# A change to a kernel

A Trainium2 kernel in raw Bass. Each change is traced through the code before it is run; then its result is given, and at the end why.

## The inputs

From the reference program:

~~~python
D_MODEL = 1024
BATCH = 1
SEQ = 512
DEPTH = 1
MIX_WIDTH = D_MODEL
POOL_WIDTH = D_MODEL // 4
POOL_WINDOWS = (2, 4, 8, 16)
POOL_GROUP = POOL_WIDTH // len(POOL_WINDOWS)
HEAD_DIM = 64
ATTN_WIDTH = MIX_WIDTH - POOL_WIDTH
N_HEADS = ATTN_WIDTH // HEAD_DIM
DILATED_CONFIGS = ((128, 1), (512, 4), (2048, 16))
BLOCK = 128
ROPE_THETA = 10000.0
IN_WIDTH = POOL_WIDTH + 3 * ATTN_WIDTH
_FF_RAW = -(-8 * D_MODEL // 3)
D_FF = ((_FF_RAW + 255) // 256) * 256
EPS = 1e-6
CHUNK = 64
Q_BLOCK = 128
H_DIFF = 4
H_FOX = 6
H_CHUNK = 6
N_PREV_CHUNKS = 8
REL_CLIP = 128
D_FF_2 = 2816
CONV_WIDTH = 3
PLE_DIM = 256
NEG_INF = -1e30
W_DIFF = H_DIFF * HEAD_DIM
W_FOX = H_FOX * HEAD_DIM
W_CHUNK = H_CHUNK * HEAD_DIM
MIX_WIDTH_2 = W_DIFF + W_FOX + W_CHUNK
IN_SIZES = (W_DIFF,) * 5 + (W_FOX,) * 3 + (H_FOX,) + (W_CHUNK,) * 3
IN_COLS = sum(IN_SIZES)
IN_SPLITS = tuple(int(c) for c in np.cumsum(IN_SIZES)[:-1])
_drawn_inputs = setup_inputs
def setup_inputs(seed=0):
    out = dict(first_inputs(seed))
    for name, value in second_inputs(seed + 1).items():
        if name != "x":
            out[name + "_2"] = value
    return out
def setup_inputs(seed=0):
    import zlib
    import numpy as np
    out = dict(_drawn_inputs(seed))
    spreads = {}
    factors = {'qk_gain_2': 3.888,
     'lam_params_2': 8.0,
     'subln_gain_2': 5.3,
     'rel_bias_2': 8.0,
     'conv_b_2': 6.306,
     'ln_ple_2': 38.568,
     'ln_ffn_2': 3.699}
    for name, (base, spread) in spreads.items():
        noise = np.random.default_rng([zlib.crc32(name.encode()), seed]).standard_normal(out[name].shape)
        drawn = base * np.exp(spread * noise) if base else spread * noise
        out[name] = __import__('jax').numpy.asarray(drawn.astype(out[name].dtype))
    for name, factor in factors.items():
        out[name] = (out[name] * factor).astype(out[name].dtype)
    return out
~~~

## The kernel

This version passes the check below. Parts that the changes do not touch are left out, as marked.

~~~python
from contextlib import ExitStack
import numpy as np
import concourse.bass as bass
from concourse import mybir
P = 128
S = 512
T = S // P
D = 1024
KB = D // P
FF = 2816
MT = FF // P
HD = 64
# ... lines 13 to 34 left out
PAIRS = 6
NPROB = 4
FALLING = (3, 2, 1, 0)
POOL_PARTS = 4
OUT_ORDER = ((1, 2, 0, 3), (1, 2, 3, 0))
ATTENDED = ("qkv", "d", "fox", "chk")
# ... lines 41 to 57 left out
    first = [("post", 0), ("pre", 0), ("post", 1), ("pre", 1), ("hook", 0)]
# ... lines 59 to 63 left out
def columns(chunk):
    kind = chunk[0]
# ... lines 66 to 73 left out
    base = FOX if kind == "fox" else CHK
    return [(base + 384 * j + P * chunk[1], P) for j in range(3)] + ([(FOX_GATE, 6)] if chunk == ("fox", 0) else [])
GATE_LOADS = 4
GATE_PIECES = [(c, t, 0, 512) for c in range(2) for t in range(T)][:-1] + [(1, T - 1, 0, 256), (1, T - 1, 256, 256)]
def width(chunk):
    return sum(w for _, w in columns(chunk))
def maps_of(chunk):
    kind, i = chunk
    return {"qkv": 0, "d": 0, "fox": 8, "chk": 14}[kind] + 2 * i, {"qkv": 0, "d": 0, "fox": 8, "chk": 14}[kind] + 2 * i + 1
def units_of(chunk):
    a, b = maps_of(chunk)
# ... lines 85 to 98 stand in the diff
        "split", "exp", "proj", "poolproj", "values", "square", "early rows", "zeros", "N", "N2", "mix",
        "split_lo", "out", "mixT", "T", "T2", "early sum", "S", "E", "PV", "PVd", "decay", "poolmix",
        "od_square", "combine", "table", "mask", "widen", "mean", "pool_d", "decay_ln", "decay_log", "decay_abs", "lam_sum",
        "lam_exp", "lam", "sum", "rows", "turn", "copy", "split_rest", "out_rows"))}
    def __init__(self, early):
        self.at, self.early = {}, early
    def rank(self, step):
        early = step[0] in ("rows", "sum") and step[1] in self.early
        return self.RANK["early " + step[0] if early else step[0]]
    def add(self, n, *steps):
        self.at.setdefault(n, []).extend(steps)
    def in_order(self):
        self.pos = {}
        for n in sorted(self.at):
            for i, s in enumerate(self.at[n]):
                self.pos[s] = n + 0.02 * self.rank(s) + 1e-5 * i
        return sorted(self.pos, key=self.pos.get)
def mixer_plan(chunks, units, diff_maps, tables, outs, late):
    b = int(diff_maps > 0)
# ... lines 118 to 124 stand in the diff
    for k, chunk in enumerate(chunks):
        first[k] = n
        if k == 0 and diff_maps:
            for i, tile in enumerate(FIRST_TILES):
                slots.add(n + i, ("proj", 0) + tile)
            n, loads = n + 2 * T, 2
            for i in range(2):
                slots.add(n - 2, ("split", 2, i))
            for i in range(2):
                slots.add(n - 2, ("split_lo", 2, i))
# ... lines 135 to 151 left out
    for k, chunk in enumerate(chunks):
        kind = chunk[0]
# ... lines 154 to 162 left out
        for t in range(T):
            n = first[k] + T + t
            if kind in ("qkv", "fox", "chk"):
                slots.add(n + 0, ("values", k, t))
            if normed:
                slots.add(n, ("square", k, t))
                slots.add(n + 0, ("sum", k, t))
            slots.add(n + {"d": 2, "fox": 1, "chk": 1}.get(kind, 0), ("rows", k, t))
        if chunk == ("fox", 0):
            slots.add(n + 2, ("decay_abs",))
            slots.add(n + 3, ("decay_ln",), ("decay_log",))
# ... lines 174 to 180 stand in the diff
            ready[maps_of(chunk)[0] // 2] = keys + (4 if chunk == ("fox", 0) else 2)
    at = -1
    for n, (m, t) in enumerate(units):
        at = max(at + 1, ready[m // 2])
        slots.add(at, ("S", m, t))
# ... lines 186 to 192 stand in the diff
                slots.add(at + 0 + (6 if diff_maps or m == units[-1][0] else 7 if m == units[-1][0] - 4 else 5), ("PV", m))
        else:
            slots.add(at + 1, ("exp", m, t))
        if m < diff_maps and m % 2:
            slots.add(at + 1, ("N2", m // 2, t))
            slots.add(at + 2, ("mix", m // 2, t))
            slots.add(at + (4, 5)[b], ("T2", m // 2, t))
# ... lines 200 to 206 stand in the diff
        slots.add(end, ("split", loads + 1, j))
        if diff_maps:
            slots.add(end, ("split_lo", loads + 1, j))
        else:
            slots.add(end + 1 + j, ("split_rest", loads + 1, j))
    if diff_maps:
        slots.add(end, ("split_rest", loads + 1, 1))
    for i, n in enumerate(outs):
        slots.add(end + n, ("out", i // 2, i % 2))
    steps = slots.in_order()
    pos = slots.pos
# ... lines 218 to 226 stand in the diff
    chunks = [("qkv", p) for p in range(PAIRS)]
    chunks.append(("pool",))
    units = sum([units_of(c) for c in chunks if c[0] in ATTENDED], [])
    late = [(("out", 0, 2), ("poolmix", 1)), (("out", 0, 3), None), (("out", 1, 2), None), (("out", 1, 3), None)]
    return chunks, units, mixer_plan(chunks, units, 0, {}, (0, 2, 4, 6), late)
def block2_plan():
    chunks = [("fox", i) for i in range(3)] + [("chk", i) for i in range(3)] + [("d", h) for h in range(4)] + [("dv",)]
    units = sum([units_of(c) for c in chunks if c[0] in ATTENDED], [])
    tables = {}
# ... lines 236 to 244 left out
        self.of, self.n = {}, dict(base)
# ... lines 246 to 260 left out
def two_blocks_kernel(nc, A, out):
# ... lines 262 to 291 left out
    for b, (cnt, steps, chunks, units, c0, norm) in enumerate(((n1, steps1, chunks1, units1, 0, 0),
                                                               (n2, steps2, chunks2, units2, C_MIX2, 2))):
        m = Mixer()
        m.b, m.cnt, m.steps, m.chunks, m.c0, m.norm = b, cnt, steps, chunks, c0, norm
        m.c_out = (C_OUT1, C_OUT2)[b]
        m.orders = (orders1, orders2)[b]
# ... lines 298 to 302 left out
        for k, chunk in enumerate(chunks):
            for half in range(1 if chunk[0] == "pool" else 2):
                m.load_at[k, half] = len(m.loads)
                m.loads.append((k, KH * half, KB if chunk[0] == "pool" else KH))
                last = ("poolproj", k, 1, POOL_PARTS - 1) if chunk[0] == "pool" else ("proj", k, half, T - 1)
# ... lines 308 to 326 left out
        for key, u in m.unit.items():
# ... lines 328 to 338 left out
        m.bank, m.returned, given = {}, {}, []
# ... lines 340 to 348 left out
        m.first_rows = cnt.of["out", 0, T - 1]["product"] + 1 - m.g_out
# ... lines 350 to 357 left out
        first = (C_UP1, C_UP2)[b]
# ... lines 359 to 366 left out
        earlier = [j for j, at_ in mx.ring_at.items() if at_ == mx.ring_at[k] - 2]
# ... lines 368 to 379 left out
        first = (9, 7, 4, 0)[t]
        return slice(first, first + t + 1)
    with ExitStack() as ctx:
        def sb(name, shape, dt=F32):
            return ctx.enter_context(nc.sbuf_tensor(name, shape, dt))
        def sem(name):
            return ctx.enter_context(nc.semaphore(name))
        x = sb("x", [P, T, D])
        h_hi = sb("h_hi", [P, KB, S], F32R)
        h_lo = sb("h_lo", [P, KB, S], F32R)
# ... lines 390 to 392 left out
        ident = sb("ident", [P, P])
# ... lines 394 to 397 left out
        x_rs = sb("x_rs", [P, 5 * T])
# ... lines 399 to 417 left out
        ps = ctx.enter_context(nc.psum_tensor("ps", [P, 8, 512], F32))
        def at(name, kib, shape, dt=F32):
# ... lines 420 to 425 left out
        h_tok = at("h_tok", 68, [P, 2, D])
# ... lines 427 to 450 left out
        mixT = at("mixT", 0, [P, KB, S])
# ... lines 452 to 461 left out
        pool_d = at("pool_d", 36, [P, 2, S])
# ... lines 463 to 480 left out
        gain_spread = sem("gain_spread")
# ... lines 482 to 488 left out
        raw_in = [sem("raw_in0"), sem("raw_in1")]
        hi_done = sem("hi_done")
        lo_done = sem("lo_done")
        products_done = sem("products_done")
        constants_set = sem("constants_set")
        y_squared = sem("y_squared")
        y_rstd = sem("y_rstd")
        x_added = sem("x_added")
        y_gained = sem("y_gained")
# ... lines 498 to 503 stand in the diff
        half_lo = sem("half_lo")
        h_tok_done = sem("h_tok_done")
        h_turned = sem("h_turned")
        h_hi_done = sem("h_hi_done")
        h_lo_done = sem("h_lo_done")
        pool_chain = sem("pool_chain")
        dve_chain = sem("dve_chain")
        bank_read = sem("bank_read")
# ... lines 512 to 678 left out
        def values(mx, k, t):
# ... lines 680 to 683 left out
        def turn_scale(mx, g, rows):
            if mx.b == 0:
                return 1.0 if g else 0.125
            return gcol[rows, g:g + 1]
        def head_rows(j):
            return slice(HD * j, HD * j + HD), slice(HD * (1 - j), HD * (1 - j) + HD)
        def source_rows(src, j):
            at_ = 2 * OUT_ORDER[src[1]][j] if isinstance(src, tuple) else 2 * j
            return (src[0] if isinstance(src, tuple) else src)[:, bass.ds(at_, RB), :]
# ... lines 693 to 698 stand in the diff
            pairs = (n - 1 - start) // 2
            assert n - start - 2 * pairs == 2 or pairs == 0 and n - start == 2
            if pairs > 1:
                with eng.Fori(0, pairs) as i:
                    for s in range(2):
                        chunk(2 * i + (start + s), start + s)
        block = ctx.enter_context(nc.Block())
        @block.sync
        def _(sp):
            def load(c, slot, src, rows=False, first=False):
# ... lines 709 to 714 left out
            def rows(w):
# ... lines 716 to 731 left out
            def mixed_pairs(w, c0):
# ... lines 733 to 742 left out
                with sp.Fori(1, N_MIXED) as q:
                    for half, (sem_, value) in enumerate(((gate_w_sums, 4 * q), (gate_w_lo, gate_pieces_done(q - 1, 2)))):
# ... lines 745 to 825 left out
        def _(pool):
# ... lines 827 to 842 left out
            def norm(b, post, hooks=()):
                for kind, t in norm_steps(b):
# ... lines 845 to 848 left out
                    elif kind == "pre":
                        pool.wait_ge(x_squared, n + 1)
                        rstd(x_rs[:, n:n + 1], x_ss[:, n:n + 1]).then_inc(x_rstd, 1)
# ... lines 852 to 863 left out
            def mixer(mx):
                own_n, own_d = mx.cnt.of[mx.steps[0]]["N"], 0
                for s in mx.orders["pool"]:
# ... lines 867 to 886 left out
                    elif kind == "N2":
# ... lines 888 to 890 left out
                        pool.wait_ge(second_rden, of["N2"] + 1)
                        pool.tensor_scalar(ratio, ratio, den_d[:, col:col + 1], lam[:, 2:3], ALU.mult, ALU.mult)\
                            .then_inc(ratio_done, 1)
                    elif kind == "N":
                        u, kn = mx.unit[s[1:]], P * (s[2] + 1)
                        pool.wait_ge(rden_done, of["N"] + 1)
# ... lines 897 to 899 left out
                    elif kind == "table":
                        i = s[1]
                        last = max(mx.unit[m, 0] for m in range(20) if table_of_map(m) == i - 2)
                        pool.wait_ge(biased, last + 1)
                        table = A["rel_table"][:, i, :] if i < 6 else A["alibi"][:, i - 6, :]
                        pool.dma_start(tables[:, i % 2, :], table).then_inc(table_in[i % 2], 16)
# ... lines 906 to 909 left out
                    elif kind in ("widen", "mean", "pool_d"):
# ... lines 911 to 933 left out
                        else:
                            pool.tensor_tensor(d, d, u, ALU.subtract).then_inc(pool_out, 1)
            def gate_sums(j, first=False):
# ... lines 937 to 944 left out
                pool.tensor_tensor(s2, s1, a11, ALU.subtract).then_inc(gate_w_sums, 1)
                pool.wait_ge(gate_w_sums, 4 * j + 2)
                pool.tensor_tensor(s4, a12, s2, ALU.subtract).then_inc(gate_w_sums, 1)
                pool.wait_ge(gate_w_lo, SEVEN * j + 2)
                pool.tensor_tensor(s3, a11, a21, ALU.subtract).then_inc(gate_w_sums, 1)
# ... lines 950 to 1038 left out
        def _(act):
# ... lines 1040 to 1092 left out
            def mixer(mx):
                of_block[0] = mx.b
                for s in mx.orders["act"]:
# ... lines 1096 to 1107 left out
                    elif kind == "turn":
# ... lines 1109 to 1113 left out
                        for i in range(2):
                            rows = head_rows(i)[0]
                            act.activation(ring[rows, tiles[i], :], ps[rows, bank, :], ACT.Copy,
                                           scale=turn_scale(mx, g, rows)).then_inc(turn_hi_done, 1)
                    elif kind == "copy":
                        tiles, turned = turn_of(mx, s[1], 0)[1], mx.cnt.of["turn", s[1], 0]["turn"]
                        act.wait_ge(turn_hi_done, 2 * (turned + 1))
                        for i in range(2):
                            rows, others = head_rows(i)
# ... lines 1123 to 1183 left out
            def row_products(src, n, c0, g0, ready, start=0, used=0, last_ready=(), ahead_of_last=None):
# ... lines 1185 to 1195 left out
                def first_rows():
                    for s, v in ready:
                        act.wait_ge(s, v)
                    rows_hi(begun, begun % 2)
# ... lines 1200 to 1226 left out
            def first_rows_hi():
                act.activation(st_hi[:, 0, :, :], hid[:, 0:RB, :], ACT.Copy).then_inc(st_hi_done, 1)
            def block_swiglu():
                def hi(name, e):
                    act.activation(piece(w_hi, name, e), piece_source(name, e), ACT.Copy).then_inc(piece_hi, 1)
                def turned_hi(n):
                    act.activation(turned_sum(n)[0], t_sums[n - 1][:, :, :], ACT.Copy).then_inc(t_hi_done, 1)
                def copy(dst, name, e):
                    act.activation(dst[:, e, :], acc(name, e), ACT.Copy).then_inc(part_copied, 1)
                def begin():
# ... lines 1237 to 1260 left out
                    for name in ("A22", "S2"):
                        act.activation(first_late(name)[0], piece_source(name, 0), ACT.Copy).then_inc(piece_hi, 1)
# ... lines 1263 to 1333 left out
            def conv_swiglu(c0, g0, hid0):
# ... lines 1335 to 1340 left out
                def hi(name):
                    act.activation(gate_piece(w_hi, name), gate_source(name), ACT.Copy).then_inc(gate_w_hi, 1)
# ... lines 1343 to 1345 left out
                def turned_hi(n):
                    act.wait_ge(t_sum2, n)
                    act.activation(t4_hi[:, :, :] if n == 4 else turned_sum2(n)[0], t_sums[n - 1][:, :, :], ACT.Copy).then_inc(t_hi_done2, 1)
                def copy(dst, name, e):
                    act.activation(dst[:, :], gate_acc(name, e), ACT.Copy).then_inc(gate_copied, 1)
                def whole_pair(i):
                    for q in range(4 if i else 0):
                        split_hi(2 * i + (c0 + 1), (c0 + 1) % 2, q, 4 * i + g0)
                    if i == 0:
                        act.wait_ge(small_turned, 1)
                        act.activation(pT[:, :, :], ps[:, 4:6, :], ACT.Copy).then_inc(pT_done, 1)
# ... lines 1357 to 1387 left out
                def mixed_pair(q, e, first=False, last=False):
                    i = q + WHOLE
                    if not first:
                        act.wait_ge(gate_part, SEVEN * q)
                        act.activation(ps[:, 1, TOK1], gate_acc("A", 1 - e), ACT.Copy).then_inc(gate_rest, 1)
# ... lines 1393 to 1462 left out
                act.activation(ps[:, 1, TOK1], gate_acc("A", 1), ACT.Copy).then_inc(gate_rest, 1)
                second_tap(q, q + WHOLE)
                second_value(q, q + WHOLE)
                silu(q + WHOLE, 1)
            def first_square(t):
                act.wait_ge(x_in[t], 16)
                mean_square(x[:, t, :], x_ss[:, t:t + 1]).then_inc(x_squared, 1)
                squared[1] += 1
            def first_high(t, half):
# ... lines 1472 to 1477 stand in the diff
                act.activation(w_hi[:, 0, q], w_raw[:, 0, q], ACT.Copy).then_inc(hi_done, 2)
            act.dma_start(gain_row[:, :], bass.AP(A["ln_pre_mix"].tensor, A["ln_pre_mix"].offset, [[D, 1], [1, D]]))\
                .then_inc(gain_in[0], 16)
# ... lines 1481 to 1487 stand in the diff
            first_high(0, 1)
            first_square(3)
            first_high(2, 0)
            first_high(1, 1)
            projection_hi(mixers[0], 1, 0)
            first_high(3, 0)
            projection_hi(mixers[0], 1, 1)
            first_high(2, 1)
            first_high(3, 1)
# ... lines 1497 to 1511 left out
            def small_rows():
                weights_hi(C_PP, G_PP - T + 2)()
                act.activation(st_hi[:, 1, :, :], pT[:, :, :], ACT.Copy).then_inc(st_hi_done, 1)
# ... lines 1515 to 1530 left out
        def _(dve):
# ... lines 1532 to 1536 left out
            def split_lo(c, slot, quarter):
                dve.wait_ge(hi_done, 4 * c + (quarter + 1))
                q = slice(QUARTER * quarter, QUARTER * quarter + QUARTER)
                dve.tensor_tensor(w_lo[:, slot, q], w_raw[:, slot, q], w_hi[:, slot, q].bitcast(F32), ALU.subtract).then_inc(lo_done, 1)
            def norm(b, post, g_y, hooks, between=None):
                for kind, t in norm_steps(b):
                    n, ny = T * b + t, T * (b - 1) + t
                    if kind == "post" and post:
# ... lines 1545 to 1548 left out
                        dve.tensor_tensor(y_scaled[:, ny % 2, :], y, gain_post[:, :], ALU.mult).then_inc(y_gained, 1)
# ... lines 1550 to 1553 left out
                        dve.scalar_tensor_tensor(out=x[:, t, :], in0=y_scaled[:, ny % 2, :], scalar=y_rs[:, ny:ny + 1],
                                                 in1=x[:, t, :], op0=ALU.mult, op1=ALU.add).then_inc(x_added, 1)
# ... lines 1556 to 1560 left out
                    elif kind == "pre":
                        dve.wait_ge(x_rstd, n + 1)
                        if t == 0 and b == 0:
                            dve.wait_ge(gain_spread, 1)
# ... lines 1565 to 1569 left out
                        dve.scalar_tensor_tensor(out=h_tok[:, n % 2, :], in0=x[:, t, :],
                                                 scalar=x_rs[:, n:n + 1], in1=gains,
                                                 op0=ALU.mult, op1=ALU.mult).then_inc(h_tok_done, 1)
                    elif kind == "turned":
                        for (part, done), (_, high) in zip(turned_parts(b, t, half_lo, h_lo_done),
                                                           turned_parts(b, t, half_hi, h_hi_done)):
                            dve.wait_ge(high, T + 1 if high is half_hi else n + 1)
                            dve.tensor_tensor(h_lo[:, part, P * t:P * t + P], turned_rows(b, t)[:, part, :],
                                              h_hi[:, part, P * t:P * t + P].bitcast(F32), ALU.subtract)\
                                .then_inc(done, 1)
                    elif kind == "hook":
                        hooks[t]()
            def projection_lo(mx, n):
                def hook():
                    c = mx.c0 + n
                    for piece in range(2):
# ... lines 1586 to 1588 left out
                        dve.tensor_tensor(w_lo[:, c % 2, q], w_raw[:, c % 2, q], w_hi[:, c % 2, q].bitcast(F32),
                                          ALU.subtract).then_inc(lo_done, 2 + both)
# ... lines 1591 to 1601 left out
            def rows_of_projection(mx, s):
# ... lines 1603 to 1606 left out
                else:
                    dve.wait_ge(products_done, mx.cnt.of["proj", k, 1, t]["product"] + 1)
# ... lines 1609 to 1638 left out
                dve.tensor_tensor(v_lo, value_columns(t), v_hi.bitcast(F32), ALU.subtract).then_inc(bank_read, 1)
            def lower_parts(mx, s, of):
                key, bank = s[2], mx.bank[s]
                col, tiles, g = turn_of(mx, s[1], key)
                dve.wait_ge(zeros_set, mx.b + 1)
                for i, tile in enumerate(tiles):
                    rows, others = head_rows(i)
                    dve.wait_ge(turn_hi_done, 2 * of["turn"] + i + 1)
# ... lines 1647 to 1668 left out
            def biased_scores(mx, m, t):
                u, kn = mx.unit[m, t], P * (t + 1)
                dve.wait_ge(scores_done, u + 1)
                if mx.b == 0:
                    table = log_count[:, S - kn:S]
                else:
                    i = table_of_map(m)
                    table = (causal if i is None else tables[:, i % 2, :])[:, S - kn:S]
# ... lines 1677 to 1686 left out
                dve.tensor_tensor_reduce(out=prob[:, u % NPROB, 0:kn], in0=ps[:, mx.bank["S", m, t], 0:kn], in1=table, scale=-1.0,
                                         scalar=BIG, op0=ALU.add, op1=ALU.min, accum_out=neg_max[:, u % 8:u % 8 + 1])\
                    .then_inc(biased, 1)
            def mixer(mx):
                for s in mx.orders["dve"]:
# ... lines 1692 to 1699 left out
                    elif kind == "poolmix":
                        dve.wait_ge(shared_filled, of["shared"] + 1)
                        dve.tensor_scalar(mixT[:, s[1], :], ps[:, mx.bank[s], :], pool_gain[:, s[1]:s[1] + 1], None, ALU.mult)\
                            .then_inc(shared_read, 1)
                    elif kind == "mixT":
                        dve.wait_ge(shared_filled, of["shared"] + 1)
# ... lines 1706 to 1715 left out
                    elif kind == "split_rest":
# ... lines 1717 to 1720 left out
                        dve.tensor_tensor(w_lo[:, c % 2, q], w_raw[:, c % 2, q], w_hi[:, c % 2, q].bitcast(F32),
                                          ALU.subtract).then_inc(lo_done, 2)
# ... lines 1723 to 1806 left out
            def block_swiglu(st0):
# ... lines 1808 to 1830 left out
                def first_pairs(i, m):
                    dve.wait_ge(gate_silu, 2 * i + m + 1)
                    dve.wait_ge(products_done, G_UP1 + 4 * i + m + 3)
                    dve.tensor_tensor(hid[:, 2 * i + m, :], act_gate[:, m, :], ps[:, 2 + m, :], ALU.mult).then_inc(hid_done, 1)
                def begin():
# ... lines 1836 to 1850 left out
                    for n, name in enumerate(("A22", "S2")):
                        high, low = first_late(name)
                        dve.wait_ge(piece_hi, n + 5)
                        dve.tensor_tensor(low, piece_source(name, 0), high.bitcast(F32), ALU.subtract).then_inc(piece_lo, 1)
# ... lines 1855 to 1911 left out
                def gated(p):
# ... lines 1913 to 1915 left out
                    dve.tensor_tensor(row, row, gate_row, ALU.mult).then_inc(hid_done, 1)
# ... lines 1917 to 1940 left out
                dve.tensor_tensor(hid_row(p + 4, TOK1), acc("A", 1), early_gate, ALU.mult).then_inc(hid_done, 1)
            def conv_swiglu(c0, g0, st0):
                def taps(dst, m, src, col, ready, count, chain0, done):
                    dve.wait_ge(ready, count)
                    dve.scalar_tensor_tensor(out=dst[:, m, 1:S], in0=src[:, 0:S - 1],
                                             scalar=conv_cols[:, 1, bass.ds(col, 1)], in1=dst[:, m, 1:S],
                                             op0=ALU.mult, op1=ALU.add).then_inc(tap_chain, 1)
                    dve.wait_ge(tap_chain, chain0)
                    return dve.scalar_tensor_tensor(out=dst[:, m, 2:S], in0=src[:, 0:S - 2],
                                                    scalar=conv_cols[:, 0, bass.ds(col, 1)], in1=dst[:, m, 2:S],
                                                    op0=ALU.mult, op1=ALU.add).then_inc(done, 1)
# ... lines 1952 to 1961 left out
                def lo(name, count):
                    dve.wait_ge(gate_w_hi, count)
                    dve.tensor_tensor(gate_piece(w_lo, name), gate_source(name), gate_piece(w_hi, name).bitcast(F32),
                                      ALU.subtract).then_inc(gate_w_lo, 1)
                def val_lo(j, quarter):
                    dve.wait_ge(val_w_hi, 4 * j + (quarter + 1))
                    at_ = val_quarter(quarter)
                    dve.tensor_tensor(w_lo[:, VAL_SLOT, at_], w_raw[:, VAL_SLOT, at_], w_hi[:, VAL_SLOT, at_].bitcast(F32),
                                      ALU.subtract).then_inc(val_w_lo, 1)
                def turned_lo(n):
# ... lines 1972 to 1979 left out
                    dve.tensor_tensor(low, t_sums[n - 1][:, :, :], hi.bitcast(F32), ALU.subtract).then_inc(t_lo_done2, 1)
# ... lines 1981 to 2023 left out
                def add(dst, name, e, copied, part, copies, row_free):
                    dve.wait_ge(gate_part, part)
                    dve.wait_ge(gate_copied, copies)
                    dve.wait_ge(gate_conv, row_free)
                    dve.tensor_tensor(dst, copied[:, :], gate_acc(name, e), ALU.add).then_inc(gate_sum, 1)
# ... lines 2029 to 2072 left out
            def first_rows(t, half):
                dve.wait_ge(x_rstd, t + 1)
                if t == 0:
                    dve.wait_ge(gain_spread, half + 1)
                if t >= 2:
                    dve.wait_ge(h_turned if half else half_turned, t - 1)
                col = slice(512 * half, 512 * half + 512)
                dve.scalar_tensor_tensor(out=h_tok[:, t % 2, col], in0=x[:, t, col], scalar=x_rs[:, t:t + 1],
                                         in1=ps[:, 6 + half, :], op0=ALU.mult, op1=ALU.mult)\
                    .then_inc(h_tok_done if half else half_tok, 1)
            def first_low(t, half):
                tok = slice(P * t, P * t + P)
                dve.wait_ge(h_hi_done if half else half_hi, t + 1)
# ... lines 2086 to 2095 stand in the diff
            first_rows(2, 0)
            first_low(0, 1)
            first_rows(3, 0)
            first_low(2, 0)
            first_low(1, 1)
            first_low(3, 0)
            first_rows(2, 1)
            first_rows(3, 1)
            first_low(2, 1)
            first_low(3, 1)
            mixer(mixers[0])
            dve.wait_ge(shared_read, n1.n["shared"])
# ... lines 2108 to 2115 left out
            dve.wait_ge(shared_read, n2.n["shared"])
# ... lines 2117 to 2139 left out
        def _(pe):
# ... lines 2141 to 2147 left out
            def turn(b, t):
                n = T * b + t
                pe.wait_ge(h_tok_done, n + 1)
                for k in range(KB):
                    tr = pe.transpose(turned_rows(b, t)[:, k, :], h_tok[:, n % 2, P * k:P * k + P], ident[:, :])
                tr.then_inc(h_turned, 1)
# ... lines 2154 to 2156 left out
            def spread_first_gains():
                pe.wait_ge(constants_set, 2)
                pe.wait_ge(gain_in[0], 16)
                for half in range(2):
                    pe.matmul(ps[:, 6 + half, :], ones_row[:, :], gain_row[:, 512 * half:512 * half + 512],
                              start=True, stop=True).then_inc(gain_spread, 1)
# ... lines 2163 to 2173 left out
                return mx.bank[s]
            def half_turn(t, half):
                pe.wait_ge(h_tok_done if half else half_tok, t + 1)
                for k in range(KH * half, KH * half + KH):
                    tr = pe.transpose(turned_rows(0, t)[:, k, :], h_tok[:, t % 2, P * k:P * k + P], ident[:, :])
                tr.then_inc(h_turned if half else half_turned, 1)
            def first_products(hi, lo):
                def of_rows(t, rows, w, ks=range(KH), start=False):
                    for i in ks:
# ... lines 2183 to 2196 stand in the diff
                of_rows(0, h_hi, lo, (0, 1))
                pe.wait_ge(half_hi, 2)
                of_rows(1, h_hi, hi, start=True)
                pe.wait_ge(lo_done, 4)
                of_rows(0, h_hi, lo, (2, 3)).then_inc(products_done, 1)
                pe.wait_ge(half_lo, 2)
                of_rows(1, h_lo, hi)
                of_rows(1, h_hi, lo, (0, 1))
                half_turn(2, 0)
                half_turn(1, 1)
                of_rows(1, h_hi, lo, (2, 3)).then_inc(products_done, 1)
                pe.wait_ge(half_hi, 3)
# ... lines 2209 to 2211 left out
                pe.wait_ge(half_lo, 3)
                of_rows(2, h_lo, hi).then_inc(products_done, 1)
                pe.wait_ge(h_lo_done, 2)
                pe.wait_ge(half_hi, 4)
                of_rows(3, h_hi, hi, start=True)
                of_rows(3, h_hi, lo)
                pe.wait_ge(half_lo, 4)
                half_turn(2, 1)
                of_rows(3, h_lo, hi).then_inc(products_done, 1)
                half_turn(3, 1)
            def mixer(mx):
                for s in mx.orders["pe"]:
                    kind, of = s[0], mx.cnt.of[s]
                    if kind == "proj":
# ... lines 2226 to 2229 left out
                        if k == 0 and mx.b and (half, t) == (0, T - 1):
                            pe.wait_ge(half_lo, T + 1)
# ... lines 2232 to 2287 left out
                    elif kind == "turn":
                        k, j = s[1], s[2]
                        col, tiles, g = turn_of(mx, k, j)
                        pe.wait_ge(bank_read, mx.cnt.of["rows", k, T - 1]["bank"] + 1)
                        bank = own_bank(mx, s)
                        for t in range(T):
                            tr = pe.transpose(ps[:, bank, P * t:P * t + P], work[:, t, col:col + P], ident[:, :])
                        tr.then_inc(shared_filled, 1)
                    elif kind == "mixT":
                        pe.wait_ge(shared_read, mx.cnt.of["PVd", s[1]]["shared"] + 1)
                        bank = own_bank(mx, s)
                        for t in range(T):
                            tr = pe.transpose(ps[:, bank, P * t:P * t + P], od[:, s[1], t, :], ident[:, :])
                        tr.then_inc(shared_filled, 1)
# ... lines 2302 to 2316 left out
                    elif kind == "S":
                        m, t = s[1:]
                        k, tile = mx.chunk_of_map[m], tile_of_map(mx, m)
                        fox = mx.b == 1 and 8 <= m < 14
                        if t == T - 1:
                            pe.wait_ge(shared_read, mx.cnt.of["turn", k, 1]["shared"] + 1)
                            pe.wait_ge(queries_copied, mx.cnt.of["turn", k, 0]["queries"] + 1)
                            if fox:
                                pe.wait_ge(shared_read, mx.cnt.of["decay",]["shared"] + 1)
                        keys = slice(0, P * (t + 1))
# ... lines 2327 to 2332 left out
                    elif kind in ("T", "T2"):
                        if kind == "T":
                            u = mx.unit[s[1:]]
                            pe.wait_ge(normed, mx.cnt.of[("N",) + s[1:]]["N"] + 1)
                        else:
                            u = mx.unit[2 * s[1] + 1, s[2]]
                            pe.wait_ge(mixed, mx.cnt.of[("mix",) + s[1:]]["mix"] + 1)
                        bank = own_bank(mx, s)
                        for j in range(s[2] + 1):
                            tr = pe.transpose(ps[:, bank, P * j:P * j + P], prob[:, u % NPROB, P * j:P * j + P], ident[:, :])
                        tr.then_inc(prob_turned, 1)
                    elif kind == "PV":
                        m = s[1]
                        pair, hh = (m - 8 * mx.b) // 2, m % 2
                        pe.wait_ge(bank_read, mx.cnt.of["rows", mx.chunk_of_map[m], T - 1]["bank"] + 1)
                        pe.wait_ge(pt_lo_done, mx.cnt.of["E", m, 0]["E"] + 1)
                        bank = own_bank(mx, s)
                        for j in range(T):
                            v, later, blocks = vs[:, (pair + 1) % 3, j, hh, :], slice(P * j, S), slice(4 * j, 3 * j + 4)
# ... lines 2352 to 2356 left out
                    elif kind == "PVd":
                        pe.wait_ge(bank_read, mx.cnt.of["rows", mx.chunks.index(("dv",)), T - 1]["bank"] + 1)
                        pe.wait_ge(pt_hi_done, mx.cnt.of["T2", 2 * s[1] + 1, 0]["turned"] + 1)
# ... lines 2360 to 2384 left out
            def row_products(n, c0, st0, b, start=0, order=range(T), bank_waits={}, between={}):
                def chunk(j, jslot, first=False):
# ... lines 2387 to 2389 left out
                    for t in (order if first else range(T)):
                        if first:
                            if t in between:
                                between[t]()
                            for s, v in bank_waits.get(t, ()):
# ... lines 2395 to 2546 left out
            def turn_small():
                pe.wait_ge(p_in, 16)
                for t in range(T):
                    for k in range(RB):
                        tr = pe.transpose(ps[:, 4 + k, P * t:P * t + P], p_tok[:, t, P * k:P * k + P], ident[:, :])
                tr.then_inc(small_turned, 1)
                pe.wait_ge(conv_in, 32)
                for j in range(4):
                    tr = pe.transpose(ps[:, 6, 2 * MT * j:2 * MT * j + 2 * MT], conv_rows[:, j, :],
# ... lines 2556 to 2638 left out
~~~

## The check

Each version is built for the chip and then run in the instruction-level simulator with its race detector on. The run must end, and the outputs must be finite and agree with the reference within bounds. A version can fail by a data race, a semaphore race, a deadlock, NaN or inf, wrong values, a read of memory that it has not written, or a refusal by the build. The simulator fills memory that was never written with NaN and refuses most reads of bytes that still belong to an earlier tile.

## Change 1, to the kernel above

~~~diff
--- before.py
+++ after.py
@@ -85,14 +85,44 @@
     if chunk[0] == "d":
         return [(m, t) for t in FALLING for m in (a, b)]
     return [(m, t) for m in (a, b) for t in FALLING]
-SHIFTS = [{"act": {"S": 0.6, "T": -0.12, "out_rows": -1.8, "split": -0.42, "values": -0.12},
-           "all": {"N": -0.12, "PV": 1.24, "T": -0.12, "mean": 1.5},
-           "dve": {"out_rows": -0.88, "split_rest": -0.3},
-           "pool": {"N": 0.6, "mean": -2.42, "pool_d": -0.9, "split_lo": -1.2}},
-          {"act": {"S": 0.12, "exp": 0.72, "od_square": 0.9, "out_rows": 0.3},
-           "all": {"PV": -1.0, "values": 0.18},
-           "dve": {"N": -0.78, "turn": 0.42},
-           "pool": {"N": -0.6, "zeros": -5.6}}]
+SHIFTS = [{"act": {"S": 0.6, "out_rows": -1.98, "split": -0.42, ("split", "last"): -1.12,
+                  ("split", "mid"): -0.52, ("values", "first"): -1.48},
+           "all": {"N": -0.12, "PV": 1.12, "T": -0.12, "mean": 0.9, "out_rows": 0.18, "rows": -0.24,
+                  ("N", "first"): -1, ("N", "last"): 0.3, ("split", "last"): 1.5, ("split_lo", "pool"): 1.5},
+           "dve": {"S": -0.12, "out_rows": -1.12, "rows": -0.12, ("N", "first"): 1.2, ("N", "last"): -0.12},
+           "pool": {"N": 0.48, "mean": -1.82, "split_lo": -2.82, ("N", "mid"): -1.26}},
+          {"act": {"S": 0.12, "T": -0.3, "T2": -0.42, "copy": 1.2, "exp": 0.12, "out_rows": -1.78,
+                  "split": -0.6, "values": 0.78, ("S", "fox"): 1, ("split", "d"): 0.9, ("split", "d0"): -0.3,
+                  ("split", "dv"): -1, ("square", "d3"): -0.6, ("turn", "d"): -0.3, ("turn", "d3"): -0.6},
+           "all": {"PV": -1, "T2": -0.48, "out": -0.9, "out_rows": -1.2, "split": 0.12, "values": 0.24,
+                  ("mix", "d0"): 0.3, ("split", "dv"): 0.12, ("split_rest", "d"): 0.3, ("turn", "d"): -0.12,
+                  ("turn", "d0"): -0.3},
+           "dve": {"E": -0.12, "N": -0.48, "N2": 0.12, "S": -0.12, "out_rows": -0.64, "split_rest": 0.18,
+                  "turn": 0.3, ("S", "fox"): 0.3, ("mix", "d"): 0.12, ("split_rest", "d"): -0.6,
+                  ("split_rest", "fox"): 0.54, ("sum", "chk"): -0.6},
+           "pool": {"N2": -0.72, "table": -0.42, "zeros": -1.64, ("N2", "d0"): 1, ("split_lo", "d0"): 0.48,
+                  ("split_lo", "out"): -0.9}}]
+def group_of(b, s, chunks):
+    kind = s[0]
+    if kind in ("rows", "sum", "square", "values", "turn", "copy", "proj"):
+        k = s[1]
+    elif kind in ("S", "exp", "N", "T", "E", "PV"):
+        k = [i for i, c in enumerate(chunks) if c[0] in ATTENDED and s[1] in maps_of(c)][0]
+    elif kind in ("N2", "mix", "T2"):
+        k = [i for i, c in enumerate(chunks) if c == ("d", s[1])][0]
+    elif kind in ("split", "split_lo", "split_rest"):
+        k = s[1] // 2
+    else:
+        return None
+    if k >= len(chunks):
+        return "out"
+    if b == 0:
+        return {0: "first", 5: "last", 6: "pool"}.get(k, "mid")
+    return {0: "fox0", 6: "d0", 7: "d", 8: "d", 9: "d3", 10: "dv"}.get(k, chunks[k][0])
+def shift(b, e, s, chunks):
+    table, g = SHIFTS[b].get(e, {}), group_of(b, s, chunks)
+    kinds = ("turn", "copy") if s[0] == "copy" else (s[0],)
+    return sum(table.get(kind, 0) + table.get((kind, g), 0) for kind in kinds)
 EARLY_LOAD = (1, 1)
 class Slots:
     RANK = {kind: i for i, kind in enumerate((
@@ -118,7 +148,7 @@
     slots, first = Slots({k for k, chunk in enumerate(chunks) if chunk[0] == "d"}), {}
     n = loads = 0
     def low_parts(load, n, shared):
-        for i, later in enumerate((0, 0) if shared else ((0, 1, 2, 2), (0, 0, 0, 1))[b]):
+        for i, later in enumerate((0, 0) if shared else ((1, 1, 2, 2), (0, 1, 2, 2))[b]):
             slots.add(n + later, ("split_lo", load, i))
         if shared:
             slots.add(n + 1, ("split_rest", load, 1))
@@ -174,7 +204,7 @@
             slots.add(n + 5, ("decay",))
         if kind in ATTENDED:
             queries = n + {"d": 3, "fox": 2, "chk": 2}.get(kind, (2, 1)[b])
-            keys = queries + (kind == "d")
+            keys = queries + (1 if kind == "d" else 0)
             slots.add(queries, ("turn", k, 0))
             slots.add(keys, ("turn", k, 1))
             slots.add(queries, ("copy", k))
@@ -186,7 +216,7 @@
         for step in tables.get(n, ()):
             slots.add(at + 1, step)
         if m >= diff_maps:
-            slots.add(at + 1, ("N", m, t))
+            slots.add(at + (1, 2)[b], ("N", m, t))
             slots.add(at + 4, ("T", m, t))
             slots.add(at + 4, ("E", m, t))
             if t == 0:
@@ -200,7 +230,7 @@
             if t == 0 and m % 4 == 3:
                 n = max(at + 5, end + 1) + m // 4
                 slots.add(n, ("PVd", m // 4), ("od_square", m // 4), ("combine", m // 4))
-                slots.add(n + (5, 2)[m // 4], ("mixT", m // 4))
+                slots.add(n + ((5, 2), (6, 2))[b][m // 4], ("mixT", m // 4))
     for j in range(2):
         for k in range(RB):
             slots.add(first[8 + j] + 4 + 2 * k if diff_maps else end - 4 + 2 * j + k, ("out_rows", j, k))
@@ -218,9 +248,9 @@
     for i, (step, mark) in enumerate(late):
         pos[step] = pos[mark] - 1e-3 + 1e-6 * i if mark in pos else 1e6 + i
     for s in pos:
-        pos[s] += SHIFTS[b].get("all", {}).get(s[0], 0)
+        pos[s] += shift(b, "all", s, chunks)
     steps = sorted(pos, key=pos.get)
-    orders = {e: sorted(pos, key=lambda s: pos[s] + SHIFTS[b].get(e, {}).get(s[0], 0)) for e in ("act", "dve", "pool")}
+    orders = {e: sorted(pos, key=lambda s: pos[s] + shift(b, e, s, chunks)) for e in ("act", "dve", "pool")}
     orders["pe"] = steps
     return steps, orders
 def block1_plan():
@@ -498,6 +528,8 @@
         x_squared = sem("x_squared")
         x_rstd = sem("x_rstd")
         first_raw = sem("first_raw")
+        quarter_tok, quarter_turned, quarter_hi = sem("quarter_tok"), sem("quarter_turned"), sem("quarter_hi")
+        quarter_lo = sem("quarter_lo")
         half_tok = sem("half_tok")
         half_turned = sem("half_turned")
         half_hi = sem("half_hi")
@@ -693,6 +725,8 @@
         def turned_rows(b, t):
             first = 2 * t if b else (4, 2, 4, 6)[t]
             return ps[:, first:first + 2, :].rearrange("p a (k n) -> p (a k) n", n=P)
+        def first_quarter_turned(q):
+            return ps[:, (4, 1)[q], 0:2 * P].rearrange("p (k n) -> p k n", n=P)
         def features(half):
             return slice(KH * half, KH * half + KH)
         def over_chunks(eng, n, chunk, start=0):
@@ -1472,6 +1506,11 @@
                 act.wait_ge(h_turned if half else half_turned, t + 1)
                 act.activation(h_hi[:, features(half), P * t:P * t + P], turned_rows(0, t)[:, features(half), :], ACT.Copy)\
                     .then_inc(h_hi_done if half else half_hi, 1)
+            def first_quarter_high(q):
+                act.wait_ge(half_turned if q else quarter_turned, 1)
+                of = slice(2 * q, 2 * q + 2)
+                act.activation(h_hi[:, of, 0:P], first_quarter_turned(q), ACT.Copy)\
+                    .then_inc(half_hi if q else quarter_hi, 1)
             def first_load_hi(part):
                 act.wait_ge(*((raw_in[0], raw_count(0)) if part else (first_raw, 16 * FIRST_PARTS)))
                 q = load_piece(mixers[0], 0, part, 2)
@@ -1481,7 +1520,8 @@
             first_square(0)
             first_square(1)
             first_load_hi(0)
-            first_high(0, 0)
+            first_quarter_high(0)
+            first_quarter_high(1)
             first_load_hi(1)
             first_high(1, 0)
             first_square(2)
@@ -2086,10 +2126,21 @@
                 dve.tensor_tensor(h_lo[:, features(half), tok], turned_rows(0, t)[:, features(half), :],
                                   h_hi[:, features(half), tok].bitcast(F32), ALU.subtract)\
                     .then_inc(h_lo_done if half else half_lo, 1)
-            first_rows(0, 0)
+            def first_quarter(q):
+                dve.wait_ge(x_rstd, 1)
+                dve.wait_ge(gain_spread, 1)
+                col = slice(256 * q, 256 * q + 256)
+                dve.scalar_tensor_tensor(out=h_tok[:, 0, col], in0=x[:, 0, col], scalar=x_rs[:, 0:1], in1=ps[:, 6, col],
+                                         op0=ALU.mult, op1=ALU.mult).then_inc(half_tok if q else quarter_tok, 1)
+            first_quarter(0)
+            first_quarter(1)
             first_rows(0, 1)
             first_rows(1, 0)
-            first_low(0, 0)
+            for q, done in enumerate((quarter_lo, half_lo)):
+                dve.wait_ge(half_hi if q else quarter_hi, 1)
+                of = slice(2 * q, 2 * q + 2)
+                dve.tensor_tensor(h_lo[:, of, 0:P], first_quarter_turned(q), h_hi[:, of, 0:P].bitcast(F32), ALU.subtract)\
+                    .then_inc(done, 1)
             projection_lo(mixers[0], 0)()
             first_low(1, 0)
             first_rows(1, 1)
@@ -2183,14 +2234,21 @@
                         mm = pe.matmul(ps[:, t, 0:width(mixers[0].chunks[0])], rows[:, i, P * t:P * t + P], w[:, i, :],
                                        start=start and i == 0, stop=False, skip_group_check=True)
                     return mm
-                half_turn(0, 0)
+                for q, (made, done) in enumerate(((quarter_tok, quarter_turned), (half_tok, half_turned))):
+                    pe.wait_ge(made, 1)
+                    for k in range(2):
+                        col = slice(P * (2 * q + k), P * (2 * q + k) + P)
+                        tr = pe.transpose(first_quarter_turned(q)[:, k, :], h_tok[:, 0, col], ident[:, :])
+                    tr.then_inc(done, 1)
                 half_turn(0, 1)
-                pe.wait_ge(half_hi, 1)
+                pe.wait_ge(quarter_hi, 1)
                 pe.wait_ge(hi_done, 2)
                 of_rows(0, h_hi, hi, (0, 1), start=True)
                 half_turn(1, 0)
+                pe.wait_ge(half_hi, 1)
                 pe.wait_ge(hi_done, 4)
                 of_rows(0, h_hi, hi, (2, 3))
+                pe.wait_ge(quarter_lo, 1)
                 pe.wait_ge(half_lo, 1)
                 of_rows(0, h_lo, hi)
                 pe.wait_ge(lo_done, 2)
~~~

### Trace

1. Hunks in order.
 - SHIFTS: new per-kind and per-group position offsets for act, dve, pool and all engines; `group_of` and `shift` read them.
 - `low_parts`: offsets of split_lo become (1,1,2,2) and (0,1,2,2).
 - `keys`: rewritten expression.
 - N: slot at+2 in block 2. mixT: n+6 for index 0 in block 2.
 - Orders now use `shift`.
 - Four semaphores: quarter_tok, quarter_turned, quarter_hi, quarter_lo.
 - `first_quarter_turned`: PSUM bank 4 or 1, columns 0 to 255.
 - ACT, DVE and PE: row tile 0, half 0, is made, turned and split in two quarters.

2. Names and shapes. `first_quarter_turned(q)` slices `ps[:, (4, 1)[q], 0:2 * P]`, which is [128,256], viewed as [128,2,128]. `h_hi[:, of, 0:P]` with `of` 0:2 or 2:4 is [128,2,128]. They agree. `[:, k, :]` is [128,128], right for a transpose. Each quarter is 1 KiB in one bank. The DVE low part takes one PSUM input and one SBUF input; `first_quarter` reads x in SBUF, gains in bank 6, and a pointer scalar. The Trainium skill allows one PSUM tensor input per Vector instruction, so both are legal.

3. Semaphore totals. Formerly row 0, half 0 gave one increment each to half_tok, half_turned, half_hi and half_lo. Now q=1 gives exactly one to each, and q=0 gives one to the quarter semaphores. After rows 1 to 3, half_lo is 4, so the printed `pe.wait_ge(half_lo, T + 1)` in block 2 keeps its meaning. No count drifts.

4. Does the q=1 increment cover q=0?
 - h_tok slot 0: `first_rows(2, 0)` waits half_turned >= 1, which rides on the last transpose of q=1. The q=0 transposes precede it on PE, and the Trainium skill says matmuls complete in program order there. DVE has also passed quarter_hi by then, itself after quarter_turned.
 - h_hi: `of_rows(0, h_hi, hi, (0, 1), start=True)` reads blocks 0 and 1, both from quarter 0, after `quarter_hi` 1. Blocks 2 and 3 come after `pe.wait_ge(half_hi, 1)`.
 - h_lo: all four blocks come after quarter_lo 1 and half_lo 1. Each read has its writer.

5. Bank 1 is the new place. Written by PE transposes at q=1; read by ACT after half_turned 1 and by DVE after half_hi 1. The next printed PE write is `of_rows(1, h_hi, hi, start=True)`. Before it PE has passed `pe.wait_ge(half_lo, 1)`, posted by the DVE read, which follows ACT's. So both readers are done. Could bits left by the transposes spoil row 1's sum? Its first matmul has start=True, which clears the bank's bits over the written quadrants.

6. Banks at the same moment. ACT reads bank 4 while PE writes bank 1, then bank 5 (`half_turn(0, 1)`); bank 0 (products) and bank 2 (`half_turn(1, 0)`) are written only after `pe.wait_ge(quarter_hi, 1)`. DVE reads bank 4 only after quarter_hi, when ACT has moved to bank 1, and bank 1 only after half_hi. DVE reads gains in bank 6 after gain_spread 1, while PE may write bank 7. `half_turn(2, 0)` rewrites bank 4 after PE waited quarter_lo. No pair meets.

7. Can the start deadlock?
 - DVE: quarter 0, quarter 1, rows(0,1), rows(1,0), low q0, low q1.
 - PE: turns q0, q1, (0,1); waits quarter_hi 1 and hi_done 2; turn (1,0) waits half_tok 2; then half_hi 1 and hi_done 4.
 - ACT: load_hi(0), high q0, high q1, load_hi(1), high(1,0).

 half_tok 2 comes from rows(1,0), before any DVE wait on ACT. hi_done 4 comes after high q1, which needs only half_turned 1. high(1,0) needs half_turned 2, posted before PE waits hi_done 4. It drains.

8. `keys = queries + (1 if kind == "d" else 0)` equals the old value.

9. Do group offsets permute N against the counter, which is numbered in `steps`? Units are at least 1 slot apart. Block 1, all: first -1.12, mid -0.12, last 0.18. DVE: first 0.08, mid -0.12, last 0.06. Pool: first -0.64, mid -0.90, last 0.66. The largest drop between groups is 0.26, below 1, so N stays in unit order on each engine. Block 2 has no N groups. In `steps`, N of the first group now sorts ahead of its own S (at-0.12 plus a small rank against at plus a larger rank). PE has no N branch printed, and S banks use `mx.unit`, so this does not reorder DVE, where N is at at+1.08.

10. rows against values on DVE: rows rank is about 0.74, less 0.36, giving 0.38; values is 0.08. In `steps`, 0.50 against 0.08. The order that increments bank_read is unchanged.

11. Shared bank readers on DVE in block 2. turn: rank about 0.76 plus 0.3, at 1.06, less for d; mixT is at an integer plus 0.26. A turn at q lies before a mixT at q+1 in both lists (0.76 and 1.06 against 1.26), and after one at q. Order holds, so shared_read thresholds fit.

12. ACT values in group first move to n-1.48 and wait for the half 1 projection at about n. What lies between on ACT? The half 1 weights of chunk 0 are split by `projection_hi(mixers[0], 1, ...)` before the mixer, so PE does not need a later ACT step there.

13. ACT copy in block 2 moves to about queries+1.98, while PE's S for fox is no earlier than queries+2 plus its rank, near 2.36, and waits queries_copied. Could a T2 close a cycle? PE T2 is at n-0.16, ACT's at n-0.58. For PE T2 after 2.36, n is at least 3, and ACT's is then 2.42, after the copy. No cycle.

14. Pool split_lo, first part, at n+1-2.82 waits on ACT's split at about n-0.94. Pool N of a unit behind it has at > n-1.92, and its PE T is near at+4, beyond n+1.9, so PE reaches the projections that free the slot first. Block 2 N at at+2 still precedes T at at+4. mixT one slot later writes a block that is read only with the last rows of the output product, since `OUT_ORDER` for block 2 ends in 0.

15. The counter class, own_bank and several waits are left out, so not every reordered pair can be closed. The printed lines show no fault. The riskiest new access is the quarter 1 transpose into bank 1, closed by `pe.wait_ge(half_lo, 1)` ahead of row 1's products. The forecast is a pass; the remaining risk is a reordering that ends in a deadlock or a race.

Verdict before the run: it passes the check (chance of passing: 77 in 100).

### Result

The version passed the check. It also gave the right result on a Trainium2 chip.

## Why change 1 passed

A near version failed with a data race:

~~~text
PsumBankConflict: PSUM bank conflict (core 0): Activation READ(ps) and the earlier PE WRITE(ps) both use PSUM bank 4, partitions 0-31, and nothing orders them: the earlier instruction is PE instruction #6 and engine Activation is only synchronized with PE instructions through #4.
Prior Instruction I-7000 :  PE Matmult out=[dt.float32@ps_set+2432:[[4096, 128], [1, 128]]] in=[dt.float32@ident_set:[[128, 128], [1, 128]], dt.float32@h_tok_53_set+384:[[2048, 128], [1, 128]]] start_tensor_calc=True stop_tensor_calc=True is_transpose=True tile_size=(128, 128) tile_position=(0, 0)  update:S[half_turned]++1
[cut]
~~~

From that version to this one (the hunks that bear on the fault; 3 others are left out):

~~~diff
--- before.py
+++ after.py
@@ -725,4 +726,6 @@
             first = 2 * t if b else (4, 2, 4, 6)[t]
             return ps[:, first:first + 2, :].rearrange("p a (k n) -> p (a k) n", n=P)
+        def first_quarter_turned(q):
+            return ps[:, (4, 1)[q], 0:2 * P].rearrange("p (k n) -> p k n", n=P)
         def features(half):
             return slice(KH * half, KH * half + KH)
@@ -1507,5 +1510,5 @@
                 act.wait_ge(half_turned if q else quarter_turned, 1)
                 of = slice(2 * q, 2 * q + 2)
-                act.activation(h_hi[:, of, 0:P], turned_rows(0, 0)[:, of, :], ACT.Copy)\
+                act.activation(h_hi[:, of, 0:P], first_quarter_turned(q), ACT.Copy)\
                     .then_inc(half_hi if q else quarter_hi, 1)
             def first_load_hi(part):
@@ -2230,6 +2237,7 @@
                 for q, (made, done) in enumerate(((quarter_tok, quarter_turned), (half_tok, half_turned))):
                     pe.wait_ge(made, 1)
-                    for k in (2 * q, 2 * q + 1):
-                        tr = pe.transpose(turned_rows(0, 0)[:, k, :], h_tok[:, 0, P * k:P * k + P], ident[:, :])
+                    for k in range(2):
+                        col = slice(P * (2 * q + k), P * (2 * q + k) + P)
+                        tr = pe.transpose(first_quarter_turned(q)[:, k, :], h_tok[:, 0, col], ident[:, :])
                     tr.then_inc(done, 1)
                 half_turn(0, 1)
~~~

The easiest place to break is the first row tile, where PE now turns quarter 1 while ACT copies quarter 0. Nothing holds PE back between the two quarters: its only wait there is `pe.wait_ge(made, 1)`, and DVE meets it without ACT. What keeps this safe is `ps[:, (4, 1)[q], 0:2 * P]`: quarter 0 lies in bank 4 and quarter 1 in bank 1.

The near version turned both quarters into `turned_rows(0, 0)`, four blocks of 128 columns in bank 4. The message names the PE write at offset 2432 = 4*512 + 384, which is block k = 3, updating `half_turned`. The ACT read in bank 4 is ordered only through PE #4, likely the last transpose of quarter 0 after the two gain matmuls. The columns are disjoint, but the PSUM page forbids two engines in one bank and quadrant at once, whatever the address. The message applies the same rule.

The borrowed bank 1 is free again in time. DVE's low part waits for ACT's copy through `half_hi`, and PE passes `pe.wait_ge(half_lo, 1)` before `of_rows(1, h_hi, hi, start=True)`, whose start flag also clears the bits there. `half_turn(2, 0)` rewrites bank 4 only after `pe.wait_ge(quarter_lo, 1)`.

The trace in hindsight. Step 6 decided it, with step 5 for the reuse of bank 1.

Step 13 is false in its ranks. S has rank 17, so "near 2.36" is 2.34; T2 has rank 15, so "n-0.16" is n-0.18, "n-0.58" is n-0.60 and "2.42" is 2.40. The order stands, but T2 exists only for the d chunks, so it says nothing of the fox copies it was set beside.

Step 9 says that S banks use `mx.unit`, but the printed code takes them from `mx.bank["S", m, t]`, which is filled in left-out lines; its "at+1.08" also left out N's rank and is at+1.24. The order of N and S on DVE stands.

Step 12's "n-1.48" left out the rank of values and is n-1.40. Step 14's "at > n-1.92" left out ranks: n-1.60 against at+0.26 gives at > n-1.86.

Steps 12 to 14 rest partly on left-out lines, as step 15 admits of the reorderings. The pass and the chip run settle those doubts for this schedule only.

To carry over. When a change splits a PSUM tile so that one engine reads the first part while PE still writes the next, check that the parts lie in different banks (or quadrants), since disjoint columns do not help. Then check that the borrowed bank's readers are waited for before its next write.
